# A change to a kernel

A Trainium2 kernel in Tile. Each change is traced through the code before it is run; then its result is given, and at the end why.

## The inputs

From the reference program:

~~~python
D_MODEL = 2048
BATCH = 1
SEQ = 512
DEPTH = 1
MIX_WIDTH = D_MODEL
ATTN_WIDTH = MIX_WIDTH // 2
LRU_WIDTH = MIX_WIDTH - ATTN_WIDTH
HEAD_DIM = 64
N_Q_HEADS = ATTN_WIDTH // HEAD_DIM
N_KV_HEADS = 4
Q_PER_KV = N_Q_HEADS // N_KV_HEADS
WINDOW = 128
BLOCK = 128
ROPE_THETA = 10000.0
LRU_BLOCK = 64
N_LRU_BLOCKS = LRU_WIDTH // LRU_BLOCK
CONV_WIDTH = 4
CONV_PAD_LEFT = 2
CONV_PAD_RIGHT = CONV_WIDTH - 1 - CONV_PAD_LEFT
LRU_C = 8.0
PEER_HEADS = 8
PEER_QDIM = 256
PEER_HALF = PEER_QDIM // 2
N_KEYS = 128
N_EXPERTS = N_KEYS * N_KEYS
PEER_TOPK = 16
PEER_CHUNK = 128
EPS = 1e-6
NEG = -1e30
Q_COLS = N_Q_HEADS * HEAD_DIM
KV_COLS = N_KV_HEADS * HEAD_DIM
IN_COLS = Q_COLS + 2 * KV_COLS + 2 * LRU_WIDTH
kernel_name = "hymba_swa_rglru_peer_encoder"
~~~

The reference program's inputs, by name, type and shape:

~~~text
x: float32 [1, 512, 2048]
g_mix: float32 [1, 2048]
w_in: float32 [1, 2048, 3584]
sink: float32 [1, 16]
conv_w: float32 [1, 4, 1024]
conv_b: float32 [1, 1024]
fwd_wa: float32 [1, 16, 64, 64]
fwd_ba: float32 [1, 1024]
fwd_wx: float32 [1, 16, 64, 64]
fwd_bx: float32 [1, 1024]
fwd_lam: float32 [1, 1024]
bwd_wa: float32 [1, 16, 64, 64]
bwd_ba: float32 [1, 1024]
bwd_wx: float32 [1, 16, 64, 64]
bwd_bx: float32 [1, 1024]
bwd_lam: float32 [1, 1024]
g_attn_out: float32 [1, 1024]
g_lru_out: float32 [1, 1024]
w_out: float32 [1, 2048, 2048]
g_ffn: float32 [1, 2048]
w_pq: float32 [1, 2048, 2048]
sub_k1: float32 [1, 8, 128, 128]
sub_k2: float32 [1, 8, 128, 128]
u_emb: float32 [1, 16384, 2048]
v_emb: float32 [1, 16384, 2048]
g_final: float32 [2048]
~~~

## The kernel

This version passes the check below. Parts that the changes do not touch are left out, as marked.

~~~python
from contextlib import ExitStack
import numpy as np
import concourse.bass as bass
import concourse.tile as tile
from concourse import mybir
from concourse._compat import with_exitstack
F32 = mybir.dt.float32
F32R = mybir.dt.float32r
I32 = mybir.dt.int32
U32 = mybir.dt.uint32
AF = mybir.ActivationFunctionType
ALU = mybir.AluOpType
AX = mybir.AxisListType
PSUM = bass.MemoryType.PSUM
DRAM = bass.MemoryType.DRAM
S = 512
D = 2048
KD = D // 128
NT = S // 128
EPS = 1e-6
NEG = -1e30
# ... lines 22 to 24 left out
NH = 8
TOPK = 16
NSLOT = NH * TOPK
NBLK = 128
GRP = 4
NG = NBLK // GRP
DT = 3
DW = DT * 128
TB = 32
NTB = DW // TB
C_GMIX = 0
# ... lines 36 to 41 left out
C_GB = 112
# ... lines 43 to 67 left out
):
    nc = tc.nc
    V, A, P, T = nc.vector, nc.scalar, nc.gpsimd, nc.tensor
    def pool(name, bufs=1, side="left", **kw):
        es = ExitStack()
        p = es.enter_context(tc.tile_pool(name=name, bufs=bufs, side=side, reuse_waits="tile", **kw))
        ctx.callback(es.close)
        return p, es.close
    ctx.enter_context(tc.manual_schedule())
    const, _ = pool("const")
    rawp, _ = pool("raw", bufs=2)
    hip, _ = pool("hi", bufs=2)
    lop, _ = pool("lo", bufs=2)
    stat, _ = pool("stat", bufs=2)
    psA = ctx.enter_context(tc.tile_pool(name="psA", bufs=4, space=PSUM))
    psB = ctx.enter_context(tc.tile_pool(name="psB", bufs=2, space=PSUM))
    psC = ctx.enter_context(tc.tile_pool(name="psC", bufs=2, space=PSUM))
    dram = ctx.enter_context(tc.tile_pool(name="dram", bufs=1, space=DRAM))
    gd = dram.tile([128, NTB, NBLK, TB], F32, name="gd")
    id_sb = const.tile([128, 128], F32, name="id_sb")
    io_sb = const.tile([128, 128], F32, name="io_sb")
    eps_sb = const.tile([128, 1], F32, name="eps_sb")
    cols_sb = const.tile([128, NCOL], F32, name="cols_sb")
    def col(c):
        return cols_sb[:, c:c + 1]
    srcs = []
    for ct in range(8):
# ... lines 95 to 97 left out
        for kq in range(4):
            srcs.append((w2[c, kq], "p k c -> p (k c)"))
    for half in (1, 0):
        for c in range(4):
            for kq in range(2):
                srcs.append((w_out[c, 2 * half + kq], "p k c -> p (k c)"))
    for c in range(4):
        for kq in range(4):
            srcs.append((w_pq[c, kq], "p k c -> p (k c)"))
    vv = v_emb.rearrange("(g j e) (c n) -> g c e j n", j=GRP, e=128, n=512)
    def usrc(g):
# ... lines 109 to 120 stand in the diff
        raw = rawp.tile([128, D], F32, tag="raw", name="raw")
        if how == "v":
            nc.sync.dma_start(out=raw.rearrange("p (j n) -> p j n", j=GRP), in_=src)
        elif how is None:
# ... lines 125 to 141 stand in the diff
    def mm3(ps, ah, al, bh, bl, first, last):
        T.matmul(ps, ah, bh, start=first, stop=False)
        T.matmul(ps, ah, bl, start=False, stop=False)
        T.matmul(ps, al, bh, start=False, stop=last)
    def rstd_of(ssq, n, w=1):
        r = stat.tile([128, w], F32, tag=f"rstd{w}", name="rstd")
        A.activation(out=r, in_=ssq, func=AF.Sqrt, scale=1.0 / n, bias=eps_sb)
        V.reciprocal(out=r, in_=r)
# ... lines 150 to 168 stand in the diff
    V.memset(xrp, 0.0)
    for g in gwt:
        V.memset(g, 0.0)
    def load_gw(ct):
        t = gwt[ct % 2]
# ... lines 174 to 198 stand in the diff
    lam = cols_sb[:, C_LAM:C_LAM + 16]
    nl = lru2.tile([128, 16], F32, name="nl")
    sg = lru2.tile([128, 16], F32, name="sg")
    t1 = lru2.tile([128, 16], F32, name="t1")
    t2 = lru2.tile([128, 16], F32, name="t2")
    V.tensor_scalar(out=nl, in0=lam, scalar1=-1.0, scalar2=None, op0=ALU.mult)
    V.tensor_tensor(sg, lam, nl, op=ALU.min)
    A.activation(out=sg, in_=sg, func=AF.Sigmoid)
    V.tensor_scalar(out=t1, in0=sg, scalar1=-1.0, scalar2=2.0, op0=ALU.mult, op1=ALU.add)
    V.reciprocal(out=t1, in_=t1)
    V.tensor_tensor(t1, t1, sg, op=ALU.mult)
    V.tensor_tensor(t2, t1, t1, op=ALU.mult)
    V.tensor_scalar(out=sp4, in0=t2, scalar1=1.0 / 17, scalar2=None, op0=ALU.mult)
    for n in (15, 13, 11, 9, 7, 5, 3):
        V.scalar_tensor_tensor(out=sp4, in0=sp4, scalar=1.0 / n, in1=t2, op0=ALU.add, op1=ALU.mult)
    V.scalar_tensor_tensor(out=sp4, in0=sp4, scalar=1.0, in1=t1, op0=ALU.add, op1=ALU.mult)
    V.tensor_scalar(out=nl, in0=nl, scalar1=0.0, scalar2=None, op0=ALU.max)
    V.scalar_tensor_tensor(out=sp4, in0=sp4, scalar=2.0, in1=nl, op0=ALU.mult, op1=ALU.add)
    V.tensor_scalar(out=sp4, in0=sp4, scalar1=4.0, scalar2=None, op0=ALU.mult)
    def proj_cm():
        hi, lo = take()
        ps = psB.tile([128, S], F32, tag="B", name="ps_cm")
        for k in range(KD):
# ... lines 222 to 285 stand in the diff
            else:
# ... lines 287 to 335 stand in the diff
    P.dma_start(out=sink_sb, in_=sink.to_broadcast([128, NQ]))
    def do_rope(src, nh, tt, dst):
        def bc(i):
            return rope_sb[:, i, tt, :].unsqueeze(1).to_broadcast([128, nh, 32])
        s4 = src.rearrange("p (h two d) -> p h two d", two=2, d=32)
        x1, x2 = s4[:, :, 0, :], s4[:, :, 1, :]
        a = rop.tile([128, nh, 32], F32, tag="ra", name="ra")
        b = rop.tile([128, nh, 32], F32, tag="rb", name="rb")
        V.tensor_tensor(a, x1, bc(0), op=ALU.mult)
        P.tensor_tensor(b, x2, bc(1), op=ALU.mult)
        V.tensor_tensor(dst[:, :, 0:32], a, b, op=ALU.subtract)
        a2 = rop.tile([128, nh, 32], F32, tag="ra", name="ra2")
        b2 = rop.tile([128, nh, 32], F32, tag="rb", name="rb2_")
        V.tensor_tensor(a2, x2, bc(0), op=ALU.mult)
        P.tensor_tensor(b2, x1, bc(1), op=ALU.mult)
        V.tensor_tensor(dst[:, :, 32:64], a2, b2, op=ALU.add)
    def transposes(src, n, dst):
        pt = psC.tile([128, 512], F32, tag="C", name="pt")
# ... lines 354 to 357 left out
        s = rop.tile([128, 512], F32, tag="st", name="st_k", bufs=4)
        A.activation(out=s[:, 0:256], in_=ps[:, 0:256], func=AF.Copy, scale=rstd[:, tt:tt + 1])
        A.activation(out=vt[:, tt, :], in_=ps[:, 256:512], func=AF.Copy, scale=rstd[:, tt:tt + 1])
# ... lines 361 to 367 left out
        s = rop.tile([128, 512], F32, tag="st", name="st_q", bufs=4)
        A.activation(out=s, in_=ps, func=AF.Copy, scale=rstd8[:, tt:tt + 1])
# ... lines 370 to 375 left out
    _, ps = next(gen)
    todo = [k_evac(tt, ps[tt]) for tt in range(NT)]
    for c in (0, 1):
        gen = piece(4, xsl(xh), xsl(xl))
        late = []
        for kq, ps in gen:
# ... lines 382 to 388 left out
        todo = [q_evac(c, tt, ps[tt]) for tt in range(NT)]
# ... lines 390 to 393 left out
    x2p, _ = pool("x2")
    yta, yta_close = pool("yta")
    att, att_close = pool("att", bufs=2, side="right")
    att1, att1_close = pool("att1", bufs=1, side="right")
    x2 = x2p.tile([128, NT, D], F32, name="x2")
    yah = yta.tile([128, 8, S], F32R, name="yah")
# ... lines 400 to 425 stand in the diff
        V.tensor_tensor(es, skv, m, op=ALU.subtract)
        V.tensor_scalar(out=m, in0=m, scalar1=-1.0, scalar2=None, op0=ALU.mult)
        A.activation(out=es, in_=es, func=AF.Exp)
        for hh in range(2):
            A.activation(out=s[:, hh, 0:nk], in_=s[:, hh, 0:nk], func=AF.Exp, bias=m[:, hh:hh + 1],
                         accum_out=den[:, hh:hh + 1])
        V.tensor_tensor(den, den, es, op=ALU.add)
        V.reciprocal(out=den, in_=den)
        return n, pr, s, den, k0, nk
    def att_pv(n, pr, s, den, k0, nk):
        nb = nk // 128
        pts = []
        for hh in range(2):
            pt = psC.tile([128, 512], F32, tag="C", name="pt_att")
            for b in range(nb):
                T.transpose(pt[:, b * 128:(b + 1) * 128], s[:, hh, b * 128:(b + 1) * 128], id_sb)
            p = att.tile([128, 384], F32, tag=f"p{hh}", name=f"p{hh}")
            A.copy(p[:, 0:nk], pt[:, 0:nk])
            pts.append(p)
        ps = psB.tile([128, 512], F32, tag="B", name="ps_o")
        kv = pr // 2
        for hh in range(2):
            for b in range(nb):
                T.matmul(ps[:, hh * 64:hh * 64 + 64], pts[hh][:, b * 128:(b + 1) * 128],
                         vt[:, k0 + b, kv * 64:kv * 64 + 64], start=(b == 0), stop=(b == nb - 1))
        if pr == 0:
            y_cur[n] = att1.tile([128, 8, 2, HD], F32, tag="ya", name="y_att")
        V.tensor_tensor(y_cur[n][:, pr], ps[:, 0:128].rearrange("p (a b) -> p a b", a=2),
# ... lines 454 to 464 stand in the diff
                T.transpose(pt[:, j * 128:(j + 1) * 128], y[:, (4 * q + j) * 128:(4 * q + j + 1) * 128], id_sb)
            for j in range(4):
                k = 4 * q + j
                pj = pt[:, j * 128:(j + 1) * 128]
                d = slice(n * 128, (n + 1) * 128)
                A.activation(out=yah[:, k, d], in_=pj, func=AF.Copy, scale=col(C_GA + k))
# ... lines 471 to 493 stand in the diff
        ps = [psA.tile([128, 512], F32, tag="A", name=f"ps_l{tt}") for tt in range(NT)]
        for kq in range(2):
            hi, lo = take()
            for kk in range(4):
                k = 4 * kq + kk
                cc = slice(kk * 512, (kk + 1) * 512)
                for tt in range(NT):
# ... lines 501 to 509 stand in the diff
    ytl_close()
    xnp, _ = pool("xn", side="right")
# ... lines 512 to 542 stand in the diff
                T.transpose(pt[:, j * 128:(j + 1) * 128], xn[:, (4 * q + j) * 128:(4 * q + j + 1) * 128], id_sb)
            if tt == 0:
                hd, ld = H0[:, 4 * q:4 * q + 4, :], L0[:, 4 * q:4 * q + 4, :]
            else:
                d = slice((tt - 1) * 128, tt * 128)
                hd, ld = H1[:, 4 * q:4 * q + 4, d], L1[:, 4 * q:4 * q + 4, d]
# ... lines 549 to 555 stand in the diff
    P.dma_start(out=sk_sb, in_=sk)
    io16 = io_sb[:, 0:16].unsqueeze(1).to_broadcast([128, 32, 16])
    def route_pe(c, tt, q):
        qt = rt1.tile([128, 4, 128], F32, tag="qt", name="qt")
        transposes(q, 4, qt)
        ps = psB.tile([128, 512], F32, tag="B", name="ps_sc")
        for j in range(4):
            T.matmul(ps[:, j * 128:(j + 1) * 128], qt[:, j, :], sk_sb[:, 4 * c + j, :], start=True, stop=True)
        sc = rt2.tile([128, 4, 128], F32, tag="sc", name="sc")
        A.copy(sc.rearrange("p a b -> p (a b)"), ps)
        return sc
    def top16(src, val, ind):
        V.max(out=val[:, 0:8], in_=src)
        V.max_index(out=ind[:, 0:8], in_max=val[:, 0:8], in_values=src)
# ... lines 570 to 576 stand in the diff
        for j in range(4):
            top16(sc[:, j, :], tv[:, j, :], ti[:, j, :])
        V.tensor_copy(tf, ti)
        cand = rt1.tile([128, 2, 256], F32, tag="cand", name="cand")
        v4 = tv.rearrange("p (h s) k -> p h s k", s=2)
        for h in range(2):
            V.tensor_tensor(cand[:, h, :].rearrange("p (a b) -> p a b", a=16),
                            v4[:, h, 0, :].unsqueeze(2).to_broadcast([128, 16, 16]),
                            v4[:, h, 1, :].unsqueeze(1).to_broadcast([128, 16, 16]), op=ALU.add)
        pos = rt2.tile([128, 2, 16], U32, tag="pos", name="pos")
        h0 = 2 * c * 16
        for h in range(2):
            top16(cand[:, h, :], gts[:, tt, h0 + 16 * h:h0 + 16 * h + 16], pos[:, h, :])
        pa = rt2.tile([128, 2, 32], U32, tag="pa", name="pa")
        pf = rt2.tile([128, 2, 32], F32, tag="pf", name="pf")
        pos2 = pos.rearrange("p a b -> p (a b)")
# ... lines 593 to 627 stand in the diff
        V.tensor_reduce(out=sm, in_=g3, op=ALU.max, axis=AX.X)
        V.tensor_tensor(g3, g3, sm.unsqueeze(2).to_broadcast([128, NH, TOPK]), op=ALU.subtract)
        A.activation(out=gts[:, tt, :], in_=gts[:, tt, :], func=AF.Exp)
# ... lines 631 to 637 stand in the diff
    V.scalar_tensor_tensor(out=ef, in0=i1f[:, 0, :], scalar=128.0, in1=i2f[:, 0, :], op0=ALU.mult, op1=ALU.add)
    V.tensor_copy(idx, ef)
    rt2_close()
    rt1_close()
# ... lines 642 to 648 stand in the diff
        pt = psC.tile([128, 512], F32, tag="C", name="pt_l")
        for j, src in enumerate((i1f, i2f, gts)):
            T.transpose(pt[:, j * 128:(j + 1) * 128], src[:, tt, :], id_sb)
        A.copy(lt.rearrange("p a b -> p (a b)"), pt[:, 0:384])
        return lt
    def g_tokens():
        for tt in range(1, NT):
            lt = g_lists(tt)
            for tb in range(128 // TB):
# ... lines 658 to 702 stand in the diff
    def gather_gen():
        a_t, w_t = {}, {}
        def u_step(h, k):
            s = h * TOPK + k
            if k == 0:
                a_t[h] = sml.tile([128, TOPK], F32, tag="act", name="act")
            g = gat.tile([128, D], F32, tag="gat", name="gu")
            P.indirect_dma_start(out=g, out_offset=None, in_=u_emb,
                                 in_offset=bass.IndirectOffsetOnAxis(ap=idx[:, s:s + 1], axis=0))
            V.scalar_tensor_tensor(out=g, in0=g, scalar=1.0, in1=xn0, op0=ALU.mult, op1=ALU.mult,
                                   accum_out=a_t[h][:, k:k + 1])
# ... lines 714 to 720 left out
            g = gat.tile([128, D], F32, tag="gat", name="gv")
# ... lines 722 to 736 left out
    def load_g(g):
        t = wp.tile([128, NTB, GRP, TB], F32, tag="G", name="G", bufs=1)
        nc.sync.dma_start(out=t, in_=gd[:, :, g * GRP:(g + 1) * GRP, :])
        return t
    def weigh(b, G, Wh, Wl):
        j = b % GRP
        ga = acts.pop(b)
        V.tensor_tensor(ga.rearrange("p (a t) -> p a t", t=TB), ga.rearrange("p (a t) -> p a t", t=TB),
                        G[:, :, j, :], op=ALU.mult)
        A.copy(Wh[:, j, :], ga)
        V.tensor_tensor(Wl[:, j, :], ga, Wh[:, j, :].bitcast(F32), op=ALU.subtract)
    def new_w():
        Wh = wp.tile([128, GRP, DW], F32R, tag="Wh", name="Wh")
        Wl = wp.tile([128, GRP, DW], F32R, tag="Wl", name="Wl")
        return Wh, Wl
    def v_unit(c, W):
        Wh, Wl = W
        hi, lo = take()
        ps = []
        for tt in range(DT):
            if tt < 2:
                ps.append(psA.tile([128, 512], F32, tag="A", name="ps_v"))
            else:
                ps.append(psC.tile([128, 512], F32, tag="C", name="ps_v2"))
        for j in range(GRP):
            cc = slice(j * 512, (j + 1) * 512)
            for tt in range(DT):
                d = slice(tt * 128, (tt + 1) * 128)
                mm3(ps[tt], Wh[:, j, d], Wl[:, j, d], hi[:, cc], lo[:, cc], j == 0, j == GRP - 1)
        return ps
    def v_add(c, ps):
        for tt in range(DT):
            d = x2[:, tt + 1, c * 512:(c + 1) * 512]
# ... lines 770 to 811 stand in the diff
    x = np.ascontiguousarray(a["x"][0])
    w_in = a["w_in"][0]
    r = {}
    r["x"] = x
    r["xt"] = x.T.reshape(4, 4, 128, S).transpose(0, 2, 1, 3)
    def cm(v):
        return v.reshape(-1, 128).T
# ... lines 819 to 822 left out
    ], axis=1)
# ... lines 824 to 839 left out
    r["v_emb"] = a["v_emb"][0]
    r["g_ffn"] = a["g_ffn"].reshape(1, D)
    r["g_final"] = a["g_final"].reshape(1, D)
    r["ident"] = np.eye(128, dtype=f)
    r["iota"] = np.broadcast_to(np.arange(128, dtype=f), (128, 128))
    inv = np.power(10000.0, (-np.arange(32, dtype=f) / f(32)).astype(np.float64)).astype(f)
# ... lines 846 to 852 stand in the diff
_OUTS = [((S, D), "float32")]
def kernel(**inputs):
    import concourse.bacc as _bacc
    from concourse.bass_utils import run_bass_kernel_spmd as _run
    nc = _bacc.Bacc("TRN2", target_bir_lowering=False, num_devices=1)
    arrays, args = {}, []
    lay = _layout(inputs)
    for name in _INS:
        a = lay[name]
        arrays[f"in_{name}_dram"] = a
        args.append(nc.dram_tensor(f"in_{name}_dram", a.shape, mybir.dt.from_np(a.dtype), kind="ExternalInput").ap())
    for i, (shape, dtype) in enumerate(_OUTS):
        dt = mybir.dt.from_np(np.dtype(dtype))
        args.append(nc.dram_tensor(f"out_{i}_dram", shape, dt, kind="ExternalOutput").ap())
# ... lines 867 to 870 left out
~~~

## The check

Each version is built for the chip and then run in the instruction-level simulator with its race detector on. The run must end, and the outputs must be finite and agree with the reference within bounds. A version can fail by a data race, a semaphore race, a deadlock, NaN or inf, wrong values, a read of memory that it has not written, or a refusal by the build. The simulator fills memory that was never written with NaN and refuses most reads of bytes that still belong to an earlier tile. Tile gives a tile its slot at its first write; tiles of one tag take their slots in the order in which the code first writes them, while other ready work may be reordered; a deadlock over slots is found when the kernel is built.

## Change 1, to the kernel above

~~~diff
--- before.py
+++ after.py
@@ -109,12 +109,13 @@
         return [(u_t[g * GRP + j], None) for j in range(GRP)]
     def vsrc(g):
         return [(vv[g, c], "v") for c in range(4)]
-    srcs += usrc(0)
+    srcs += usrc(0) + usrc(1)
     for g in range(NG):
-        if g + 1 < NG:
-            srcs += usrc(g + 1)
         srcs += vsrc(g)
-    st = {"next": 0, "split": 0}
+        if g + 2 < NG:
+            srcs += usrc(g + 2)
+    N1 = 16
+    st = {"next": 0, "split": 0, "n3": N1, "xp": None}
     parts = {}
     def split(i):
         src, how = srcs[i]
@@ -125,17 +126,18 @@
             nc.sync.dma_start(out=raw, in_=src)
         else:
             nc.sync.dma_start(out=raw, in_=src.rearrange(how))
-        hi = hip.tile([128, D], F32R, tag="hi", name="hi")
-        lo = lop.tile([128, D], F32R, tag="lo", name="lo")
+        extra = i < st["n3"] and i % 3 == 2
+        hi = (st["xp"] if extra else hip).tile([128, D], F32R, tag="hi", name="hi")
+        lo = (st["xp"] if extra else lop).tile([128, D], F32R, tag="lo", name="lo")
         A.copy(hi, raw)
         V.tensor_tensor(lo, raw, hi.bitcast(F32), op=ALU.subtract)
         parts[i] = (hi, lo)
-    def ahead(n=2):
+    def ahead(n):
         while st["split"] < min(st["next"] + n, len(srcs)):
             split(st["split"])
             st["split"] += 1
-    def take():
-        ahead(2)
+    def take(n=2):
+        ahead(3 if st["next"] + 2 < st["n3"] else n)
         i = st["next"]
         st["next"] += 1
         return parts.pop(i)
@@ -150,19 +152,32 @@
         return r
     xgp, xg_close = pool("xg")
     ytl, ytl_close = pool("ytl", side="right")
+    hx, hx_close = pool("hx", side="right")
+    st["xp"] = hx
     lru1, lru1_close = pool("lru1", side="right")
     lru2, lru2_close = pool("lru2", bufs=1, side="right")
     xh = xgp.tile([128, KD, S], F32R, name="xh")
     xl = xgp.tile([128, KD, S], F32R, name="xl")
     ylh = ytl.tile([128, 8, S], F32R, name="ylh")
     yll = ytl.tile([128, 8, S], F32R, name="yll")
-    y_lru = lru1.tile([128, 8, S], F32, name="y_lru")
     rbc = lru1.tile([128, S], F32, name="rbc")
     ones = lru1.tile([128, 128], F32, name="ones")
     sp4 = lru1.tile([128, 16], F32, name="sp4")
     gwt = [lru1.tile([128, 4, 128], F32, name=f"gwt{i}") for i in range(2)]
     xrp = lru1.tile([128, S + 3], F32, name="xrp")
     nc.sync.dma_start(out=cols_sb, in_=cols)
+    ahead(1)
+    for u in range(4):
+        raw = rawp.tile([128, D], F32, tag="raw", name="raw")
+        nc.sync.dma_start(out=raw, in_=xt[u].rearrange("p k t -> p (k t)"))
+        for kk in range(4):
+            k = 4 * u + kk
+            r = raw[:, kk * S:(kk + 1) * S]
+            A.activation(out=xh[:, k, :], in_=r, func=AF.Copy, scale=col(C_GMIX + k))
+            V.scalar_tensor_tensor(out=xl[:, k, :], in0=r, scalar=col(C_GMIX + k),
+                                   in1=xh[:, k, :].bitcast(F32), op0=ALU.mult, op1=ALU.subtract)
+        if u == 2:
+            ahead(2)
     P.dma_start(out=id_sb, in_=ident)
     V.memset(eps_sb, EPS)
     V.memset(ones, 1.0)
@@ -174,25 +189,17 @@
         P.dma_start(out=t[0:64, :, 0:64], in_=gw[ct, 0:64])
         P.dma_start(out=t[64:128, :, 64:128], in_=gw[ct, 64:128])
     load_gw(0)
-    for u in range(4):
-        raw = rawp.tile([128, D], F32, tag="raw", name="raw")
-        nc.sync.dma_start(out=raw, in_=xt[u].rearrange("p k t -> p (k t)"))
-        for kk in range(4):
-            k = 4 * u + kk
-            r = raw[:, kk * S:(kk + 1) * S]
-            A.activation(out=xh[:, k, :], in_=r, func=AF.Copy, scale=col(C_GMIX + k))
-            V.scalar_tensor_tensor(out=xl[:, k, :], in0=r, scalar=col(C_GMIX + k),
-                                   in1=xh[:, k, :].bitcast(F32), op0=ALU.mult, op1=ALU.subtract)
-        if u == 0:
-            ahead(1)
     ssq = stat.tile([128, NT], F32, name="ssq")
     for tt in range(NT):
-        raw = rawp.tile([128, D], F32, tag="raw", name="raw")
-        nc.sync.dma_start(out=raw, in_=x[tt * 128:(tt + 1) * 128, :])
-        A.activation(out=raw, in_=raw, func=AF.Square, accum_out=ssq[:, tt:tt + 1])
+        xs = lru2.tile([128, D], F32, tag="xs", name="xs")
+        nc.sync.dma_start(out=xs, in_=x[tt * 128:(tt + 1) * 128, :])
+        A.activation(out=xs, in_=xs, func=AF.Square, accum_out=ssq[:, tt:tt + 1])
+    ahead(3)
     r4 = rstd_of(ssq, D, NT)
     rstd = const.tile([128, NT], F32, name="rstd")
     rstd8 = const.tile([128, NT], F32, name="rstd8")
+    rstdb = const.tile([128, NT], F32, name="rstdb")
+    rstda = const.tile([128, NT], F32, name="rstda")
     V.tensor_copy(rstd, r4)
     V.tensor_scalar(out=rstd8, in0=r4, scalar1=HD ** -0.5, scalar2=None, op0=ALU.mult)
     P.dma_start(out=io_sb, in_=iota)
@@ -222,64 +229,58 @@
             c = slice(k * 128, (k + 1) * 128)
             mm3(ps, hi[:, c], lo[:, c], xh[:, k, :], xl[:, k, :], k == 0, k == KD - 1)
         return ps
-    ps_y = [None]
-    def y_ssq(ct, ysq):
-        if ct == 0:
-            ps_y[0] = psC.tile([128, S], F32, tag="C", name="ps_y")
-        T.matmul(ps_y[0], ones, ysq, start=(ct == 0), stop=(ct == 7))
-    pend = []
-    for ct in range(8):
-        ps_r = proj_cm()
-        if ct == 0:
-            ps_rb = psC.tile([128, S], F32, tag="C", name="ps_rb")
-            for tt in range(NT):
-                rb = lru2.tile([128, 128], F32, tag="rb", name="rb")
-                V.tensor_scalar(out=rb, in0=ones, scalar1=rstd[:, tt:tt + 1], scalar2=None, op0=ALU.mult)
-                T.matmul(ps_rb[:, tt * 128:(tt + 1) * 128], rb, id_sb, start=True, stop=True)
-            V.tensor_copy(rbc, ps_rb)
-        if ct + 1 < 8:
-            load_gw(ct + 1)
-        V.tensor_tensor(xrp[:, 2:2 + S], ps_r, rbc, op=ALU.mult)
-        cv = lru2.tile([128, S], F32, tag="cv", name="cv")
+    ps_y = psC.tile([128, NT], F32, tag="C", name="ps_y")
+    cvs, gls, gpss, seqs = {}, {}, {}, {}
+    def lru_conv(ct, ps):
+        V.tensor_tensor(xrp[:, 2:2 + S], ps, rbc, op=ALU.mult)
+        cv = lru2.tile([128, S], F32, tag="cv", name="cv", bufs=2)
         V.tensor_scalar(out=cv, in0=xrp[:, 0:S], scalar1=col(C_CW + ct), scalar2=col(C_CB + ct),
                         op0=ALU.mult, op1=ALU.add)
         for j in range(1, 4):
             V.scalar_tensor_tensor(out=cv, in0=xrp[:, j:j + S], scalar=col(C_CW + 8 * j + ct),
                                    in1=cv, op0=ALU.mult, op1=ALU.add)
-        ps_g = proj_cm()
-        gl = lru2.tile([128, S], F32, tag="gl", name="gl")
-        V.tensor_tensor(gl, ps_g, rbc, op=ALU.mult)
+        cvs[ct] = cv
+    def lru_gates(ct):
         gps = []
         for g in range(4):
             p = psA.tile([128, S], F32, tag="A", name=f"ps_gate{g}")
-            T.matmul(p, gwt[ct % 2][:, g, :], cv, start=True, stop=True)
+            T.matmul(p, gwt[ct % 2][:, g, :], cvs[ct], start=True, stop=True)
             gps.append(p)
-        for f in pend:
-            y_ssq(*f)
-        pend = []
-        hs = []
+        gpss[ct] = gps
+        if ct + 2 < 8:
+            load_gw(ct + 2)
+    def lru_act(ct):
+        gps = gpss.pop(ct)
         rt, it, sq = [], [], []
         for d in range(2):
             r = lru2.tile([128, S], F32, tag=f"r{d}", name=f"r{d}")
             i = lru2.tile([128, S], F32, tag=f"i{d}", name=f"i{d}")
             A.activation(out=r, in_=gps[2 * d], func=AF.Sigmoid, bias=col(C_BA + 8 * d + ct))
             A.activation(out=i, in_=gps[2 * d + 1], func=AF.Sigmoid, bias=col(C_BX + 8 * d + ct))
-            A.activation(out=r, in_=r, func=AF.Tanh, scale=sp4[:, 8 * d + ct:8 * d + ct + 1])
             rt.append(r)
             it.append(i)
+        for d in range(2):
+            r = rt[d]
+            A.activation(out=r, in_=r, func=AF.Tanh, scale=sp4[:, 8 * d + ct:8 * d + ct + 1])
         for d in range(2):
             s = lru2.tile([128, S], F32, tag=f"s{d}", name=f"s{d}")
             A.activation(out=s, in_=rt[d], func=AF.Sqrt)
             sq.append(s)
-        A.activation(out=gl, in_=gl, func=AF.Gelu_apprx_tanh)
+        A.activation(out=gls[ct], in_=gls[ct], func=AF.Gelu_apprx_tanh)
+        seqs[ct] = (rt, it, sq)
+    def lru_scan(ct):
+        rt, it, sq = seqs.pop(ct)
+        cv, gl = cvs.pop(ct), gls.pop(ct)
+        hs = []
+        for d in range(2):
+            P.tensor_tensor(it[d], it[d], cv, op=ALU.mult)
         for d in range(2):
             r, i, s = rt[d], it[d], sq[d]
-            P.tensor_tensor(i, i, cv, op=ALU.mult)
             V.tensor_scalar(out=r, in0=r, scalar1=1.0, scalar2=None, op0=ALU.add)
             V.reciprocal(out=r, in_=r)
             V.scalar_tensor_tensor(out=s, in0=s, scalar=2.0, in1=r, op0=ALU.mult, op1=ALU.mult)
+            V.tensor_scalar(out=r, in0=r, scalar1=2.0, scalar2=-1.0, op0=ALU.mult, op1=ALU.add)
             V.tensor_tensor(s, s, i, op=ALU.mult)
-            V.tensor_scalar(out=r, in0=r, scalar1=2.0, scalar2=-1.0, op0=ALU.mult, op1=ALU.add)
             h = lru2.tile([128, S], F32, tag=f"h{d}", name=f"h{d}")
             if d == 0:
                 V.tensor_tensor_scan(out=h, data0=r, data1=s, initial=0.0, op0=ALU.mult, op1=ALU.add)
@@ -287,49 +288,82 @@
                 V.tensor_tensor_scan(out=h[:, ::-1], data0=r[:, ::-1], data1=s[:, ::-1], initial=0.0,
                                      op0=ALU.mult, op1=ALU.add)
             hs.append(h)
-        y = y_lru[:, ct, :]
-        V.tensor_tensor(y, hs[0], hs[1], op=ALU.add)
+        y = hs[0]
+        V.tensor_tensor(y, y, hs[1], op=ALU.add)
         V.tensor_tensor(y, y, gl, op=ALU.mult)
         ysq = lru2.tile([128, S], F32, tag="ysq", name="ysq")
         P.tensor_tensor(ysq, y, y, op=ALU.mult)
-        pend.append((ct, ysq))
-    def piece(c_units, lh, ll):
+        A.activation(out=ylh[:, ct, :], in_=y, func=AF.Copy, scale=col(C_GB + ct))
+        V.scalar_tensor_tensor(out=yll[:, ct, :], in0=y, scalar=col(C_GB + ct),
+                               in1=ylh[:, ct, :].bitcast(F32), op0=ALU.mult, op1=ALU.subtract)
+        return ysq
+    def y_ssq(ct, ysq):
+        for tt in range(NT):
+            T.matmul(ps_y[:, tt:tt + 1], ysq[:, tt * 128:(tt + 1) * 128], ones[:, 0:1],
+                     start=(ct == 0 and tt == 0), stop=(ct == 7 and tt == NT - 1))
+    pend = []
+    for ct in range(8):
+        ps_r = proj_cm()
+        if ct == 0:
+            load_gw(1)
+            ps_rb = psC.tile([128, S], F32, tag="C", name="ps_rb")
+            for tt in range(NT):
+                rb = lru2.tile([128, 128], F32, tag="rb", name="rb")
+                V.tensor_scalar(out=rb, in0=ones, scalar1=rstd[:, tt:tt + 1], scalar2=None, op0=ALU.mult)
+                T.matmul(ps_rb[:, tt * 128:(tt + 1) * 128], rb, id_sb, start=True, stop=True)
+            V.tensor_copy(rbc, ps_rb)
+        else:
+            lru_gates(ct - 1)
+            lru_act(ct - 1)
+        lru_conv(ct, ps_r)
+        ps_g = proj_cm()
+        for f in pend:
+            y_ssq(*f)
+        pend = []
+        gl = lru2.tile([128, S], F32, tag="gl", name="gl", bufs=2)
+        V.tensor_tensor(gl, ps_g, rbc, op=ALU.mult)
+        gls[ct] = gl
+        if ct > 0:
+            pend.append((ct - 1, lru_scan(ct - 1)))
+    def piece(c_units, lh, ll, outer=None):
         ps = [psA.tile([128, 512], F32, tag="A", name=f"ps_p{tt}") for tt in range(NT)]
         nk = 4 * c_units
         for kq in range(c_units):
             hi, lo = take()
-            for kk in range(4):
+            todo = [(kk, tt) for kk in range(4) for tt in range(NT)]
+            if kq == 0 and outer:
+                todo = [(kk, tt) for tt in outer for kk in range(4)]
+            for kk, tt in todo:
                 k = 4 * kq + kk
                 c = slice(kk * 512, (kk + 1) * 512)
-                for tt in range(NT):
-                    mm3(ps[tt], lh(k, tt), ll(k, tt), hi[:, c], lo[:, c], k == 0, k == nk - 1)
+                mm3(ps[tt], lh(k, tt), ll(k, tt), hi[:, c], lo[:, c], k == 0, k == nk - 1)
             yield kq, ps
     def xsl(t):
         return lambda k, tt: t[:, k, tt * 128:(tt + 1) * 128]
     gen = piece(4, xsl(xh), xsl(xl))
+    lru_gates(7)
+    lru_act(7)
     next(gen)
     for f in pend:
         y_ssq(*f)
-    rb2 = lru1.tile([128, S], F32, name="rb2")
-    A.activation(out=rb2, in_=ps_y[0], func=AF.Sqrt, scale=1.0 / 1024, bias=eps_sb)
-    V.reciprocal(out=rb2, in_=rb2)
-    for ct in range(8):
-        y = y_lru[:, ct, :]
-        V.scalar_tensor_tensor(out=y, in0=y, scalar=col(C_GB + ct), in1=rb2, op0=ALU.mult, op1=ALU.mult)
-        A.copy(ylh[:, ct, :], y)
-        V.tensor_tensor(yll[:, ct, :], y, ylh[:, ct, :].bitcast(F32), op=ALU.subtract)
-        if ct == 3:
-            next(gen)
+    ysq7 = lru_scan(7)
     next(gen)
+    y_ssq(7, ysq7)
+    next(gen)
+    ssqb = stat.tile([128, NT], F32, name="ssqb")
+    V.tensor_copy(ssqb, ps_y)
+    rb4 = rstd_of(ssqb, 1024, NT)
+    V.tensor_copy(rstdb, rb4)
     lru2_close()
     lru1_close()
+    hx_close()
     qkp, qk_close = pool("qk", side="right")
     rop, rop_close = pool("rop", bufs=2, side="right")
     qT = qkp.tile([128, 8, S], F32, name="qT")
     kT = qkp.tile([128, NKV, S], F32, name="kT")
     vt = qkp.tile([128, NT, NKV * HD], F32, name="vt")
     rope_sb = qkp.tile([128, 2, NT, 32], F32, name="rope_sb")
-    mask_sb = qkp.tile([128, 2, 128], F32, name="mask_sb")
+    mask_sb = qkp.tile([128, 384], F32, name="mask_sb")
     sink_sb = qkp.tile([128, NQ], F32, name="sink_sb")
     P.dma_start(out=rope_sb, in_=rope)
     P.dma_start(out=mask_sb, in_=mask)
@@ -400,26 +434,21 @@
     yal = yta.tile([128, 8, S], F32R, name="yal")
     P.dma_start(out=x2, in_=x.rearrange("(t p) d -> p t d", p=128))
     y_cur = {}
+    ssqa = stat.tile([128, NT], F32, name="ssqa")
     def att_scores(n, pr):
         k0, k1 = max(n - 1, 0), min(n + 1, NT - 1)
         nk = (k1 - k0 + 1) * 128
-        s = att.tile([128, 2, 384], F32, tag="s", name="s_att", bufs=3)
+        s = att.tile([128, 2, 384], F32, tag="s", name="s_att", bufs=4)
         for hh in range(2):
             ps = psB.tile([128, 512], F32, tag="B", name="ps_s")
             pl = slice(hh * 64, hh * 64 + 64)
             T.matmul(ps[:, 0:nk], qT[pl, pr, n * 128:(n + 1) * 128],
                      kT[pl, pr // 2, k0 * 128:k0 * 128 + nk], start=True, stop=True)
-            o = 0
-            for kb in range(k0, k1 + 1):
-                if kb == n:
-                    V.tensor_copy(s[:, hh, o:o + 128], ps[:, o:o + 128])
-                else:
-                    V.tensor_tensor(s[:, hh, o:o + 128], ps[:, o:o + 128], mask_sb[:, 0 if kb < n else 1, :],
-                                    op=ALU.add)
-                o += 128
-        m = att.tile([128, 2], F32, tag="m", name="m_att")
-        den = att.tile([128, 2], F32, tag="den", name="den")
-        es = att.tile([128, 2], F32, tag="es", name="es")
+            mo = (k0 - n + 1) * 128
+            V.tensor_tensor(s[:, hh, 0:nk], ps[:, 0:nk], mask_sb[:, mo:mo + nk], op=ALU.add)
+        m = att.tile([128, 2], F32, tag="m", name="m_att", bufs=4)
+        den = att.tile([128, 2], F32, tag="den", name="den", bufs=4)
+        es = att.tile([128, 2], F32, tag="es", name="es", bufs=4)
         skv = sink_sb[:, 2 * pr:2 * pr + 2]
         V.tensor_reduce(out=m, in_=s[:, :, 0:nk], op=ALU.max, axis=AX.X)
         V.tensor_tensor(m, m, skv, op=ALU.max)
@@ -454,11 +483,8 @@
                         den.unsqueeze(2).to_broadcast([128, 2, HD]), op=ALU.mult)
     def att_out(n):
         y = y_cur.pop(n).rearrange("p a b c -> p (a b c)")
-        sq = att1.tile([128, 1], F32, tag="sq", name="sq")
         jk = att1.tile([128, 1024], F32, tag="jk", name="jk")
-        A.activation(out=jk, in_=y, func=AF.Square, accum_out=sq)
-        r = rstd_of(sq, 1024)
-        V.tensor_scalar(out=y, in0=y, scalar1=r, scalar2=None, op0=ALU.mult)
+        A.activation(out=jk, in_=y, func=AF.Square, accum_out=ssqa[:, n:n + 1])
         for q in range(2):
             pt = psC.tile([128, 512], F32, tag="C", name="pt_y")
             for j in range(4):
@@ -471,23 +497,24 @@
                 V.scalar_tensor_tensor(out=yal[:, k, d], in0=pj, scalar=col(C_GA + k),
                                        in1=yah[:, k, d].bitcast(F32), op0=ALU.mult, op1=ALU.subtract)
     def att_gen():
-        prev = None
+        prev = []
         for n in range(NT):
             for pr in range(8):
-                cur = att_scores(n, pr)
+                prev.append(att_scores(n, pr))
                 yield
-                if prev is not None:
-                    att_pv(*prev)
-                    if prev[1] == 7:
-                        att_out(prev[0])
-                prev = cur
-        yield
-        att_pv(*prev)
-        att_out(prev[0])
-    def add_piece(c, ps):
+                if len(prev) > 2:
+                    f = prev.pop(0)
+                    att_pv(*f)
+                    if f[1] == 7:
+                        att_out(f[0])
+        for f in prev:
+            yield
+            att_pv(*f)
+        att_out(NT - 1)
+    def add_piece(c, ps, r):
         for tt in range(NT):
             d = x2[:, tt, c * 512:(c + 1) * 512]
-            V.tensor_tensor(d, ps[tt], d, op=ALU.add)
+            V.scalar_tensor_tensor(out=d, in0=ps[tt], scalar=r[:, tt:tt + 1], in1=d, op0=ALU.mult, op1=ALU.add)
     ag = att_gen()
     next(ag)
     for c in range(4):
@@ -501,9 +528,11 @@
                     d = slice(tt * 128, (tt + 1) * 128)
                     mm3(ps[tt], ylh[:, k, d], yll[:, k, d], hi[:, cc], lo[:, cc], k == 0, k == 7)
                 next(ag, None)
-        add_piece(c, ps)
+        add_piece(c, ps, rstdb)
     for _ in ag:
         pass
+    ra4 = rstd_of(ssqa, 1024, NT)
+    V.tensor_copy(rstda, ra4)
     att1_close()
     att_close()
     qk_close()
@@ -512,31 +541,26 @@
     H1 = xnp.tile([128, KD, DW], F32R, name="H1")
     L1 = xnp.tile([128, KD, DW], F32R, name="L1")
     xn0 = xnp.tile([128, D], F32, name="xn0")
-    for c in range(4):
-        for kq, ps in piece(2, xsl(yah), xsl(yal)):
-            pass
-        add_piece(c, ps)
-    yta_close()
-    lst, _ = pool("lst")
-    h0p, h0_close = pool("h0")
-    tmp, tmp_close = pool("tmp")
-    idx = lst.tile([128, NSLOT], I32, name="idx")
-    gate0 = lst.tile([128, NSLOT], F32, name="gate0")
-    i1f = lst.tile([128, NT, NSLOT], F32, name="i1f")
-    i2f = lst.tile([128, NT, NSLOT], F32, name="i2f")
-    gts = lst.tile([128, NT, NSLOT], F32, name="gts")
-    H0 = h0p.tile([128, KD, 128], F32R, name="H0")
-    L0 = h0p.tile([128, KD, 128], F32R, name="L0")
-    gbc = tmp.tile([128, D], F32, name="gbc")
+    uap, _ = pool("ua", bufs=GRP, side="right")
+    gbp, gb_close = pool("gb", side="right")
+    gbc = gbp.tile([128, D], F32, name="gbc")
     P.dma_start(out=gbc, in_=g_ffn.to_broadcast([128, D]))
-    def xh_of(t0, t1):
-        return lambda k, tt: t0[:, k, :] if tt == 0 else t1[:, k, (tt - 1) * 128:tt * 128]
-    for tt in range(NT):
-        xn = xn0 if tt == 0 else tmp.tile([128, D], F32, tag="xn", name="xn")
+    sq4 = gbp.tile([128, NT, 4], F32, name="sq4")
+    jk4 = gbp.tile([128, 512], F32, name="jk4")
+    def sq_piece(c, tt):
+        A.activation(out=jk4, in_=x2[:, tt, c * 512:(c + 1) * 512], func=AF.Square, accum_out=sq4[:, tt, c:c + 1])
+    def add_tile(c, tt, p, r):
+        d = x2[:, tt, c * 512:(c + 1) * 512]
+        V.scalar_tensor_tensor(out=d, in0=p, scalar=r[:, tt:tt + 1], in1=d, op0=ALU.mult, op1=ALU.add)
+        sq_piece(c, tt)
+    def norm_tile(tt):
+        xn = xn0 if tt == 0 else gbp.tile([128, D], F32, tag="xn", name="xn")
         sq = stat.tile([128, 1], F32, tag="sqx", name="sqx")
-        A.activation(out=xn, in_=x2[:, tt, :], func=AF.Square, accum_out=sq)
+        V.tensor_reduce(out=sq, in_=sq4[:, tt, :], op=ALU.add, axis=AX.X)
         r = rstd_of(sq, D)
         V.scalar_tensor_tensor(out=xn, in0=x2[:, tt, :], scalar=r, in1=gbc, op0=ALU.mult, op1=ALU.mult)
+        return xn
+    def xnt_tile(tt, xn):
         for q in range(4):
             pt = psC.tile([128, 512], F32, tag="C", name="pt_x")
             for j in range(4):
@@ -549,7 +573,41 @@
             p3 = pt.rearrange("p (j t) -> p j t", j=4)
             A.copy(hd, p3)
             V.tensor_tensor(ld, p3, hd.bitcast(F32), op=ALU.subtract)
-    tmp_close()
+    for c in range(3):
+        for kq, ps in piece(2, xsl(yah), xsl(yal)):
+            pass
+        for tt in range(NT):
+            add_tile(c, tt, ps[tt], rstda)
+    un = [take(), take(1)]
+    order = (1, 2, 3, 0)
+    done = []
+    for tt in order:
+        p = psA.tile([128, 512], F32, tag="A", name=f"ps_z{tt}")
+        d = slice(tt * 128, (tt + 1) * 128)
+        for k in range(8):
+            hi, lo = un[k // 4]
+            cc = slice((k % 4) * 512, (k % 4 + 1) * 512)
+            mm3(p, yah[:, k, d], yal[:, k, d], hi[:, cc], lo[:, cc], k == 0, k == 7)
+        add_tile(3, tt, p, rstda)
+        if done:
+            xnt_tile(*done.pop(0))
+        done.append((tt, norm_tile(tt)))
+    yta_close()
+    lst, _ = pool("lst")
+    ga1p, _ = pool("ga1", bufs=GRP)
+    lst2, lst2_close = pool("lst2")
+    h0p, h0_close = pool("h0")
+    idx = lst.tile([128, NSLOT], I32, name="idx")
+    gate0 = lst.tile([128, NSLOT], F32, name="gate0")
+    i1f = lst2.tile([128, NT, NSLOT], F32, name="i1f")
+    i2f = lst2.tile([128, NT, NSLOT], F32, name="i2f")
+    gts = lst2.tile([128, NT, NSLOT], F32, name="gts")
+    H0 = h0p.tile([128, KD, 128], F32R, name="H0")
+    L0 = h0p.tile([128, KD, 128], F32R, name="L0")
+    xnt_tile(*done.pop(0))
+    gb_close()
+    def xh_of(t0, t1):
+        return lambda k, tt: t0[:, k, :] if tt == 0 else t1[:, k, (tt - 1) * 128:tt * 128]
     rt1, rt1_close = pool("rt1")
     rt2, rt2_close = pool("rt2", bufs=2)
     sk_sb = rt1.tile([128, 16, 128], F32, name="sk_sb")
@@ -570,7 +628,13 @@
         V.match_replace(out=src, in_to_replace=val[:, 0:8], in_values=src, imm_value=-3.0e38)
         V.max(out=val[:, 8:16], in_=src)
         V.max_index(out=ind[:, 8:16], in_max=val[:, 8:16], in_values=src)
+    late_red = []
+    def flush_red():
+        for d, eq in late_red:
+            V.tensor_reduce(out=d, in_=eq, op=ALU.add, axis=AX.X)
+        late_red.clear()
     def route_dve(c, tt, sc):
+        eqs = []
         tv = rt2.tile([128, 4, 16], F32, tag="tv", name="tv")
         ti = rt2.tile([128, 4, 16], U32, tag="ti", name="ti")
         tf = rt2.tile([128, 4, 16], F32, tag="tf", name="tf")
@@ -593,35 +657,34 @@
         V.tensor_scalar(out=pa[:, 0, :], in0=pos2, scalar1=4, scalar2=None, op0=ALU.logical_shift_right)
         V.tensor_scalar(out=pa[:, 1, :], in0=pos2, scalar1=15, scalar2=None, op0=ALU.bitwise_and)
         V.tensor_copy(pf, pa)
+        flush_red()
         for s, dst in ((0, i1f), (1, i2f)):
-            eq = rt1.tile([128, 32, 16], F32, tag="eq", name="eq")
-            V.tensor_tensor(eq, pf[:, s, :].unsqueeze(2).to_broadcast([128, 32, 16]), io16, op=ALU.is_equal)
+            eq = rt1.tile([128, 32, 16], F32, tag=f"eq{s}", name="eq")
+            P.tensor_tensor(eq, pf[:, s, :].unsqueeze(2).to_broadcast([128, 32, 16]), io16, op=ALU.subtract)
+            V.tensor_scalar(out=eq, in0=eq, scalar1=0.0, scalar2=None, op0=ALU.is_equal)
             for h in range(2):
-                V.tensor_tensor(eq[:, 16 * h:16 * h + 16, :], eq[:, 16 * h:16 * h + 16, :],
+                P.tensor_tensor(eq[:, 16 * h:16 * h + 16, :], eq[:, 16 * h:16 * h + 16, :],
                                 tf[:, 2 * h + s, :].unsqueeze(1).to_broadcast([128, 16, 16]), op=ALU.mult)
-            V.tensor_reduce(out=dst[:, tt, h0:h0 + 32], in_=eq, op=ALU.add, axis=AX.X)
+            eqs.append((dst[:, tt, h0:h0 + 32], eq))
+        return eqs
     queue = []
     def route_step():
         if queue:
-            c, tt, q = queue.pop(0)
-            sc = route_pe(c, tt, q)
-            route_dve(c, tt, sc)
+            f = queue.pop(0)
+            sc = route_pe(*f)
+            late_red.extend(route_dve(f[0], f[1], sc))
     for c in range(4):
-        for kq, ps in piece(4, xh_of(H0, H1), xh_of(L0, L1)):
+        for kq, ps in piece(4, xh_of(H0, H1), xh_of(L0, L1), order if c == 0 else None):
             if kq < 3:
                 route_step()
-        last = queue.pop(0) if queue else None
         qs = []
         for tt in range(NT):
-            if tt == 3 and last is not None:
-                sc = route_pe(*last)
-                route_dve(last[0], last[1], sc)
+            if tt == 3:
+                route_step()
             q = rt1.tile([128, 512], F32, tag=f"q{tt}", name=f"q{tt}")
             A.copy(q, ps[tt])
             qs.append((c, tt, q))
         queue += qs
-    while queue:
-        route_step()
     def softmax_gates(tt):
         g3 = gts[:, tt, :].rearrange("p (h k) -> p h k", h=NH)
         sm = stat.tile([128, NH], F32, tag="sm", name="sm")
@@ -631,7 +694,25 @@
         V.tensor_reduce(out=sm, in_=g3, op=ALU.add, axis=AX.X)
         V.reciprocal(out=sm, in_=sm)
         V.tensor_tensor(g3, g3, sm.unsqueeze(2).to_broadcast([128, NH, TOPK]), op=ALU.mult)
-    for tt in range(NT):
+    def u_block(b):
+        hi, lo = take()
+        ps = psB.tile([128, 512], F32, tag="B", name="ps_u")
+        for k in range(KD):
+            c = slice(k * 128, (k + 1) * 128)
+            mm3(ps[:, 0:DW], hi[:, c], lo[:, c], H1[:, k, :], L1[:, k, :], k == 0, k == KD - 1)
+        return ps
+    acts = {}
+    def gelu_block(b, ps):
+        p = ga1p if b // GRP == 1 else uap
+        ga = p.tile([128, DW], F32, tag="ga", name="ga")
+        A.activation(out=ga, in_=ps[:, 0:DW], func=AF.Gelu_apprx_tanh)
+        acts[b] = ga
+    for j in range(GRP):
+        ps = u_block(j)
+        route_step()
+        gelu_block(j, ps)
+    flush_red()
+    for tt in (1, 2, 3, 0):
         softmax_gates(tt)
     V.tensor_copy(gate0, gts[:, 0, :])
     ef = rt1.tile([128, NSLOT], F32, name="ef")
@@ -642,7 +723,6 @@
     h0_close()
     gsp, gs_close = pool("gst", bufs=1)
     oh, oh_close = pool("oh", bufs=2)
-    uap, _ = pool("ua", bufs=1, side="right")
     NB = 8
     def g_lists(tt):
         lt = oh.tile([128, 3, 128], F32, tag="lt", name="lt")
@@ -658,45 +738,34 @@
                 stg = gsp.tile([128, NBLK, TB], F32, tag="stg", name="stg")
                 for t0 in range(0, TB, NB):
                     ta = tb * TB + t0
-                    B = oh.tile([128, NB, 128], F32, tag="B", name="ohB")
+                    B = oh.tile([128, NB, 128], F32, tag="B", name="ohB", bufs=3)
                     P.tensor_tensor(B, io_sb.unsqueeze(1).to_broadcast([128, NB, 128]),
                                     lt[:, 1, ta:ta + NB].unsqueeze(2).to_broadcast([128, NB, 128]),
                                     op=ALU.subtract)
                     V.tensor_scalar(out=B, in0=B, scalar1=0.0, scalar2=None, op0=ALU.is_equal)
                     for tq in range(0, NB, 4):
                         ps = psC.tile([128, 4, 128], F32, tag="C", name="ps_G")
+                        Ao = oh.tile([128, 4, 128], F32, tag="A", name="ohA", bufs=3)
                         for t in range(4):
                             tk = ta + tq + t
-                            Ao = oh.tile([128, 128], F32, tag="A", name="ohA", bufs=4)
-                            V.tensor_scalar(out=Ao, in0=io_sb, scalar1=lt[:, 0, tk:tk + 1],
+                            V.tensor_scalar(out=Ao[:, t, :], in0=io_sb, scalar1=lt[:, 0, tk:tk + 1],
                                             scalar2=lt[:, 2, tk:tk + 1], op0=ALU.is_equal, op1=ALU.mult)
-                            T.matmul(ps[:, t, :], B[:, tq + t, :], Ao, start=True, stop=True)
+                            T.matmul(ps[:, t, :], B[:, tq + t, :], Ao[:, t, :], start=True, stop=True)
                         A.copy(stg[:, :, t0 + tq:t0 + tq + 4], ps.rearrange("p t i -> p i t"))
                     yield
                 nc.sync.dma_start(out=gd[:, (tt - 1) * (128 // TB) + tb], in_=stg)
-    acts = {}
-    def u_block(b):
-        hi, lo = take()
-        ps = psB.tile([128, 512], F32, tag="B", name="ps_u")
-        for k in range(KD):
-            c = slice(k * 128, (k + 1) * 128)
-            mm3(ps[:, 0:DW], hi[:, c], lo[:, c], H1[:, k, :], L1[:, k, :], k == 0, k == KD - 1)
-        return ps
-    def gelu_block(b, ps):
-        ga = uap.tile([128, DW], F32, tag="ga", name="ga", bufs=GRP)
-        A.activation(out=ga, in_=ps[:, 0:DW], func=AF.Gelu_apprx_tanh)
-        acts[b] = ga
     gt_gen = g_tokens()
     nstep = DW // NB
     for j in range(GRP):
         for _ in range(nstep // GRP):
             next(gt_gen, None)
-        ps = u_block(j)
-        gelu_block(j, ps)
+        ps = u_block(GRP + j)
+        gelu_block(GRP + j, ps)
     for _ in gt_gen:
         pass
     oh_close()
     gs_close()
+    lst2_close()
     wp, w_close = pool("w", bufs=2)
     gat, gat_close = pool("gat", bufs=3, side="right")
     sml, sml_close = pool("sml", bufs=2)
@@ -770,42 +839,42 @@
             V.tensor_tensor(d, ps[tt], d, op=ALU.add)
     def tick():
         next(gg, None)
-    G = load_g(0)
-    Wc = new_w()
-    for j in range(GRP):
-        weigh(j, G, *Wc)
+    Ws = {}
+    def weigh_group(g):
+        G = load_g(g)
+        Ws[g] = new_w()
+        for j in range(GRP):
+            weigh(g * GRP + j, G, *Ws[g])
+    weigh_group(0)
+    weigh_group(1)
     for g in range(NG):
-        Wn = None
-        if g + 1 < NG:
-            G = load_g(g + 1)
-            Wn = new_w()
+        W = Ws.pop(g)
+        n2 = g + 2 < NG
+        for c in range(4):
+            ps = v_unit(c, W)
+            v_add(c, ps)
+            tick()
+            if c == 1 and n2:
+                G = load_g(g + 2)
+        if n2:
+            Ws[g + 2] = new_w()
             for j in range(GRP):
-                b = (g + 1) * GRP + j
+                b = (g + 2) * GRP + j
                 ps = u_block(b)
                 gelu_block(b, ps)
-                weigh(b, G, *Wn)
+                weigh(b, G, *Ws[g + 2])
                 tick()
-        for c in range(4):
-            ps = v_unit(c, Wc)
-            v_add(c, ps)
-            tick()
-        Wc = Wn
     for _ in gg:
         pass
-    sml_close()
-    gat_close()
-    w_close()
-    fin, fin_close = pool("fin", bufs=2)
-    gf = fin.tile([128, D], F32, tag="gf", name="gf", bufs=1)
+    gf = rawp.tile([128, D], F32, tag="raw", name="gf")
     P.dma_start(out=gf, in_=g_final.to_broadcast([128, D]))
-    for tt in (1, 2, 3, 0):
-        o = fin.tile([128, D], F32, tag="o", name="o")
+    for tt in (0, 1, 2, 3):
+        o = gat.tile([128, D], F32, tag="gat", name="o")
         sq = stat.tile([128, 1], F32, tag="sqx", name="sqf")
         A.activation(out=o, in_=x2[:, tt, :], func=AF.Square, accum_out=sq)
         r = rstd_of(sq, D)
         V.scalar_tensor_tensor(out=o, in0=x2[:, tt, :], scalar=r, in1=gf, op0=ALU.mult, op1=ALU.mult)
         nc.sync.dma_start(out=out[tt * 128:(tt + 1) * 128, :], in_=o)
-    fin_close()
 def _layout(inp):
     f = np.float32
     a = {k: np.asarray(v) for k, v in inp.items()}
@@ -846,7 +915,8 @@
     ang = np.arange(S, dtype=f)[:, None] * inv[None, :]
     r["rope"] = np.stack([np.cos(ang), np.sin(ang)]).astype(f).reshape(2, NT, 128, 32).transpose(2, 0, 1, 3)
     i, j = np.arange(128)[:, None], np.arange(128)[None, :]
-    r["mask"] = np.stack([np.where(j >= i, 0.0, NEG), np.where(j <= i, 0.0, NEG)], axis=1).astype(f)
+    r["mask"] = np.concatenate([np.where(j >= i, 0.0, NEG), np.zeros((128, 128)), np.where(j <= i, 0.0, NEG)],
+                               axis=1).astype(f)
     return {k: np.ascontiguousarray(v) for k, v in r.items()}
 _INS = ["x", "xt", "cols", "w1", "w2", "gw", "sink", "w_out", "w_pq", "sk", "u_t", "u_emb", "v_emb",
         "g_ffn", "g_final", "ident", "iota", "rope", "mask"]
~~~

### Trace

1. Hunks in order.
 - `srcs` becomes u0, u1, v0, u2, v1, u3 and so on. `split` sends some of the first 16 units to `hx`, and `take(n)` may run three ahead.
 - Setup moves the `xt` loads earlier, adds tag `xs`, drops `y_lru`, and adds `rstdb` and `rstda`.
 - The LRU is pipelined by one `ct`, and `ps_y` shrinks to [128,4].
 - The mask becomes [128,384]. Attention lags by two and normalisation moves into `add_piece`.
 - The x2 norm is interleaved with the last output piece. Pools `ua`, `gb`, `ga1` and `lst2` are new.
 - Routing puts `eq` on GpSimd with late reductions. Group 0 of u runs during routing and group 1 during the one-hot build.
 - The main loop runs two groups ahead, and the tail reuses `raw` and `gat`.

2. Do consumers meet the source order? Before the main loop come `u_block(j)` for 0..3 and `u_block(GRP + j)` for 4..7. Trip g=0 takes four v units, then u of group 2; g=1 takes v1, then u3. At g=NG-2, `n2` is false, so v of NG-1 follows. The list has the same guard, `g + 2 < NG`, so every unit matches.

3. Can the three-ahead split wait on a slot freed later? At next=0 units 0, 1 and 2 are split; unit 2 goes to `hx`. At next=1 unit 3 needs unit 0's `hi` slot, and unit 0's matmuls are already issued. At next=2 unit 4 needs unit 1's; at next=3 unit 5 needs unit 2's `hx` slot. At next=13 unit 15 needs unit 12's, and at next=15 unit 16 needs unit 13's. Each predecessor is consumed earlier in the code. `hx_close()` comes after unit 14 is used. No cycle forms.

4. LRU lifetimes. At trip ct, `lru_conv(ct)` writes a second `cv` while `lru_scan(ct - 1)` still needs the first; `bufs=2` holds both, and `gl` likewise. `r`, `i`, `s` and `h` have one slot: scan(ct-2) ends trip ct-1, before `lru_act(ct - 1)`. `ysq` is read by `y_ssq` before the next scan writes it. `gwt[ct % 2]` is reloaded after its gates are issued; `load_gw(1)` precedes gates(1). After the loop gates(7) and act(7) precede `next(gen)`, then `y_ssq` of 6, then scan 7. The piece's four A tiles are first written after the gates, whose readers are already issued. Moving `r*2-1` ahead of `s*i` changes neither value. All closes.

5. Is `ps_y` accumulated correctly in one bank? The only start is at ct=0, tt=0, on column 0. By the Trainium skill's PSUM page this clears bits across the whole bank for the written quadrants, all four here. Columns 1 to 3 of ct=0 then find clear bits and overwrite; later trips add. Each matmul puts 128 tokens on partitions and sums 128 channels. No second start hits that bank: `ps_rb` has the other C slot, and no other C tile is printed before `V.tensor_copy(ssqb, ps_y)`. The single stop on column 3 has no hardware effect according to that page. The bytes read are all written.

6. Is moving the scales legal algebraically? `rstdb` is one value per token, and `ps[tt]` has tokens on partitions, so `in0=ps[tt], scalar=r[:, tt:tt + 1]` equals scaling y first. `ssqa` gathers the unscaled y, one column per n, all four written before `ra4`. The gains C_GB and C_GA stay per channel in the split. Each update has one PSUM tensor input.

7. Mask: n=0 gives mo=128, nk=256: zeros, then `j <= i`. n=1 gives mo=0, nk=384. n=3 gives mo=0, nk=256: `j >= i`, then zeros. This matches the old branches. With a lag of two, three `s` tiles are live and four slots exist. `ya` for n+1 begins after `att_out(n)`; the last two entries are drained, then `att_out(NT - 1)`.

8. Space in the LRU phase, bytes per partition, with NCOL taken as 120 from the printed uses: const 1664, raw/hi/lo 49152, stat about 448, xg 65536, ytl 32768, hx 16384, lru1 8800, lru2 35584 (xs 8192, cv and gl 8192, eight sequences 16384, the rest 2816). The sum is 210336. The skill's SBUF page gives about 208 KiB, 212992. It fits by about 2.6 KiB.

9. Other tight phases. Attention: 51264 + x2 32768 + yta 32768 + ytl 32768 + qk 31296 + att 18816 + att1 8192 = 207872. Routing: 177216 + rt1 25088 + rt2 6912 = 209216. Main loop: 51264 + 32768 + lst 1024 + ga1 6144 + xn 57344 + ua 6144 + w 30720 + gat 24576 = 209984, plus a small `sml`. All are below 212992. Pool closes follow stack order on both sides: gb above ua above xn; rt2, rt1, h0; oh, gst, lst2.

10. Norm interleave. `sq4[:, tt, c]` is filled for c 0..2 by the loop and c=3 by `add_tile(3, ...)`, before `norm_tile`. For order 1, 2, 3, 0 the single `xn` slot is transposed by `xnt_tile` before the next norm. Tile 0 uses `xn0`, and its transpose comes after H0 exists. `un` holds both `hi` slots, but `take(1)` splits nothing further. In the next piece `outer` visits all 16 pairs, k=0 first for each bank.

11. Routing. `flush_red()` precedes the new `eq0`/`eq1` writes and also runs once at the end, before `ef` reads `i1f`. Four queued c=3 items meet four `route_step()` calls. `q3` is rewritten after the step that consumes its predecessor. GpSimd operands (`pf`, `io16`, `tf`, `eq`) are all SBUF.

12. Main loop. Groups 0 and 1 of `ga` sit in separate pools; group 2 reuses `uap` after `weigh_group(0)`. `new_w` for g+2 takes the slots of g after its four v units. One `G` suffices: at c==1 the previous G has been weighed. `gate0` and `idx` outlive `lst2_close()`. `gf` takes a `raw` slot after the last split, and `o` takes `gat` slots after `gg` is drained. Lines 722 to 736 are not printed.

13. Forecast: no fault was found. The riskiest new access is the four-column accumulation in `ps_y` with one start, closed by `start=(ct == 0 and tt == 0)` and the bank-wide bit clear. The LRU-phase space sum is the next doubt and closes with about 2.6 KiB spare. A pass is expected.

Verdict before the run: it passes the check (chance of passing: 86 in 100).

### Result

The version passed the check.

## Why change 1 passed

A near version deadlocked:

~~~text
DeadlockException: Deadlock detected!
Tile raw_5012 (needed by I-5013, InstDMACopy from kernel.py::128) is waiting for a slot of tag 'raw' (without tag= or offset=, a tile's tag is its name) of pool 'raw' (bufs=2); all of that tag's slots are held by raw_4952, raw_4958.
Tile pt_x_4754 (needed by I-4755, InstMatmult from kernel.py::567) is waiting for a slot of tag 'C' of pool 'psC' (bufs=2); all of that tag's slots are held by pt_x_4740, pt_x_4747.
Tile xn_4733 (needed by I-4739, InstTensorScalarPtr from kernel.py::561) is waiting for a slot of tag 'xn' (without tag= or offset=, a tile's tag is its name) of pool 'gb' (bufs=1); all of that tag's slots are held by xn_4699.
[cut]
~~~

From that version to this one:

~~~diff
--- before.py
+++ after.py
@@ -590,7 +590,7 @@
             mm3(p, yah[:, k, d], yal[:, k, d], hi[:, cc], lo[:, cc], k == 0, k == 7)
         add_tile(3, tt, p, rstda)
+        if done:
+            xnt_tile(*done.pop(0))
         done.append((tt, norm_tile(tt)))
-        if len(done) > 1:
-            xnt_tile(*done.pop(0))
     yta_close()
     lst, _ = pool("lst")
~~~

The easiest place to break is the single `xn` slot of pool `gb`. In `norm_tile`, tiles 1, 2 and 3 each write an `xn`, and the slot frees only when `xnt_tile` has transposed the previous one. This version keeps `if done:` / `xnt_tile(*done.pop(0))` ahead of `done.append((tt, norm_tile(tt)))`, so the last reader stands before the next writer. Tile 0 writes `xn0` and needs no slot of that tag.

The near version put the norm first and deadlocked at build. The message names `xn_4733`, needed by I-4739 from the `V.scalar_tensor_tensor` of `norm_tile`, waiting for the slot held by `xn_4699`. It also names `pt_x_4754`, waiting for tag `C`, whose two slots are held by `pt_x_4740` and `pt_x_4747`.

The likely cycle is this. The transposes of `xn_4699` need more `pt_x` slots. Those slots free only after `V.tensor_tensor(ld, p3, hd.bitcast(F32), op=ALU.subtract)`. With the norm written first, that subtraction stands behind I-4739 on VectorE. The `raw_5012` wait is likely a consequence.

The deciding rule comes from the kernel's `tc.manual_schedule()`, the check's statement and the message: under `tc.manual_schedule()` each engine issues its instructions in the order written, and a cycle over slots is refused at build.

On a chip. No chip run of this version is shown, and a pass in the simulator leaves that open.

The trace in hindsight. The forecast was right. Step 10 decided it: "the single `xn` slot is transposed by `xnt_tile` before the next norm" is the order that the near version reverses. The step did not follow the link through the two `C` slots and the VectorE order, and step 13 ranked `ps_y` as the riskiest access instead.

Step 1 is false where it says "Pools `ua`, `gb`, `ga1` and `lst2` are new": `ua` already stood in the removed line `uap, _ = pool("ua", bufs=1, side="right")`, and was moved and given `bufs=GRP`. Its words "normalisation moves into `add_piece`" hold only for the LRU half with `rstdb`: the attention half applies `rstda` in `add_tile`.

The sums 210336, 207872, 209216 and 209984 recount. The pass settles for the checker the space doubt of step 8 and the one-start accumulation of step 5. Step 8 took NCOL from printed uses, and step 12 left lines 722 to 736 unread.

To carry over. When a loop is software-pipelined over a tag with one slot, check that the code writes the previous tile's last reader before the next tile's first write, and follow that reader's own PSUM slots back to the engine that must free them.
